# A change to a kernel

A Trainium2 kernel in raw Bass. Each change is traced through the code before it is run; then its result is given, and at the end why.

## The inputs

From the reference program:

~~~python
D_MODEL = 1024
BATCH = 1
SEQ = 256
DEPTH = 2
DEC_BATCH = 8
DEC_SEQ = 4
PAST_LEN = 2048
PAGE_SIZE = 128
RET_HEADS = 8
RET_DK = 64
RET_DV = 128
GLA_HEADS = 4
GLA_DK = 128
GLA_DV = 256
GLA_GATE_RANK = 16
GLA_GATE_NORM = 16.0
RWKV_HEADS = 16
RWKV_HD = 64
RWKV_W = RWKV_HEADS * RWKV_HD
RWKV_DECAY_RANK = 64
RWKV_A_RANK = 64
RWKV_GATE_RANK = 128
RWKV_GN_EPS = 64e-5
D_FF = 2816
N_EXPERTS = 8
TOP_K = 2
N_BRANCH = 3
CHUNK = 64
ROPE_BASE = 10000.0
EPS = 1e-6
RET_PROJ = 2 * RET_HEADS * RET_DK + 2 * RET_HEADS * RET_DV
GLA_PROJ = 2 * GLA_HEADS * GLA_DK + 2 * GLA_HEADS * GLA_DV + GLA_GATE_RANK
RWKV_PROJ = 3 * RWKV_W + RWKV_DECAY_RANK + RWKV_A_RANK + RWKV_GATE_RANK
MERGE_COLS = N_BRANCH * D_MODEL
IN_COLS = RET_PROJ + GLA_PROJ + RWKV_PROJ + MERGE_COLS
kernel_name = 'hybrid_retention_rwkv7_gla_decoder_step'
~~~

The reference program's inputs, by name, type and shape:

~~~text
x_prompt: float32 [1, 256, 1024]
x_sample: float32 [8, 4, 1024]
state_ret: float32 [2, 8, 8, 64, 128]
state_gla: float32 [2, 8, 4, 128, 256]
state_rwkv: float32 [2, 8, 16, 64, 64]
state_shift: float32 [2, 8, 3328]
norm_mix: float32 [2, 1024]
norm_ffn: float32 [2, 1024]
w_in: float32 [2, 1024, 12560]
gla_gk_up: float32 [2, 16, 512]
gla_gk_bias: float32 [2, 512]
gla_norm_w: float32 [2, 256]
rwkv_mu: float32 [2, 3328]
rwkv_w0: float32 [2, 1024]
rwkv_w_up: float32 [2, 64, 1024]
rwkv_a0: float32 [2, 1024]
rwkv_a_up: float32 [2, 64, 1024]
rwkv_g_up: float32 [2, 128, 1024]
rwkv_kk_scale: float32 [2, 1024]
rwkv_ka: float32 [2, 1024]
rwkv_rk: float32 [2, 16, 64]
rwkv_ln_w: float32 [2, 1024]
rwkv_ln_b: float32 [2, 1024]
w_branch: float32 [2, 3, 1024, 1024]
w_out: float32 [2, 1024, 1024]
ffn_w1: float32 [1, 1024, 2816]
ffn_w3: float32 [1, 1024, 2816]
ffn_w2: float32 [1, 2816, 1024]
moe_router: float32 [1, 1024, 8]
moe_w1: float32 [1, 8, 1024, 2816]
moe_w3: float32 [1, 8, 1024, 2816]
moe_w2: float32 [1, 8, 2816, 1024]
norm_final: float32 [1024]
~~~

## The kernel

This version passes the check below. Parts that the changes do not touch are left out, as marked.

~~~python
from contextlib import ExitStack, contextmanager
import numpy as np
import concourse.bass as bass
from concourse import mybir
F32 = mybir.dt.float32
U32 = mybir.dt.uint32
U8 = mybir.dt.uint8
ALU = mybir.AluOpType
ACT = mybir.ActivationFunctionType
D = 1024
DEPTH = 2
NP = 256
NB, NT = 8, 4
NS = NB * NT
T = NP + NS
# ... lines 16 to 18 left out
RET_H, RET_DK, RET_DV = 8, 64, 128
GLA_H, GLA_DK, GLA_DV, GLA_RANK = 4, 128, 256, 16
# ... lines 21 to 26 left out
NE = 8
CAP, LAST_CAP, LARGE = 88, 76, 4
FIXED = NE - 1
PASS_OF_RANK = (0, 1, 2, 3, 4, 5, 6, 7)
OVERFLOWS = 7
# ... lines 32 to 41 left out
STREAM = ((3, 8), (GLA_H, 6), (GLA_H, 6), (KT, 4), (2, 8), (1, 8))
# ... lines 43 to 48 left out
RW_ORDER = tuple(range(6 * i, 6 * i + 6) for i in range(GLA_H))
# ... lines 50 to 55 left out
HALF = T // 2
PAIRS_UP, PAIRS_DOWN = KT // 2, FT // 2
FF_SLABS = UP_SLABS + DOWN_SLABS
V_MIX, V_FFN, V_GKB, V_GNW, V_MU, V_W0, V_A0, V_KKS, V_KA, V_RK, V_LNW, V_LNB, NV = (
# ... lines 60 to 62 left out
GT = NS // 2
UP = NP + GT + CH
LEVELS64 = LEVELS[:-1]
def constants():
# ... lines 67 to 86 left out
    dif = i[None, :] - i[:, None]
# ... lines 88 to 131 left out
    first, first_x, second = m[0][rows, :CH], m[0].T[rows, :CH], m[1][rows, :CH]
    m += [x[rows, :CH] for x in m[:len(LEVELS64)]] + [x.T[rows, :CH] for x in m[:len(LEVELS64)]]
    m += [first_x, first_x, first_x & sample, (first & sample)[:, :GT], (second & sample)[:, :GT]]
    row, tok = rows[:, None], np.arange(GT)[None, :]
# ... lines 136 to 141 left out
class Signals:
    def __init__(self, nc, phase):
        self.nc, self.phase, self.sems = nc, phase, {}
    def __call__(self, name):
        if name not in self.sems:
            self.sems[name] = self.nc.alloc_semaphore(name=f"{self.phase}_{name}")
# ... lines 148 to 151 left out
        sig = Signals(nc, name)
        with nc.Block() as block:
            yield block, sig
def rep(ap, axis, n):
    shape = list(ap.shape)
    return ap.unsqueeze(axis).to_broadcast(shape[:axis] + [n] + shape[axis:])
def wide(ap, n):
    return ap.to_broadcast(list(ap.shape[:-1]) + [n])
def build(nc, xT_in, w_mix, w_lora, w_rank, w_gkup, vec_in, vecf_in, router_in, w_ff, s_ret, s_gla, s_rw,
# ... lines 161 to 166 left out
    proj = sb("proj", [128, 24, T])
# ... lines 168 to 172 left out
    vec = sb("vec", [128, NV])
# ... lines 174 to 179 left out
    work = sb("work", [128, WORK])
    psum = nc.alloc_psum_tensor("psum", [128, 8 * 512], F32)
# ... lines 182 to 202 left out
    def grant(eng, *sems, by=1):
        for sem in sems:
            eng.sem_inc(sem, by)
# ... lines 206 to 244 left out
    SAMPLE = slice(NP, T)
# ... lines 246 to 251 left out
    ROW = 1 + NP + (NT + 1) * NB
    class Kept:
        def __init__(self):
            w = Work()
            self.cum, self.shin, self.shout = w(4, T), w(RW_SLABS, NB), w(RW_SLABS, 1 + NB)
# ... lines 257 to 261 left out
    def rw_slab(n):
        if n in RW_ORDER[0]:
            return merged[:, 2 + RW_ORDER[0].index(n), :]
        return proj[:, rw_place(n), :]
    y_rw = [rw_slab(KT + j) for j in range(KT)]
# ... lines 267 to 296 left out
    def load_first_group(sp, p, start=0):
        before = STREAM[p - 1][1] if p else 0
        for s in range(start, STREAM[p][1]):
            if p:
                sp.wait_ge(slab_done, slabs_before(layer, p) - before + min(s + 1, before))
# ... lines 302 to 311 left out
    def load_ff_slab(sp, e, j, s, done, n=KT):
# ... lines 313 to 326 left out
    def flat(ap):
        return ap.rearrange("p n t -> p (n t)")
# ... lines 329 to 344 left out
    def seven_products(pe, sig, q, side, a1, a2, sums, xsums, h, ready=lambda k: None, last_free=lambda: None,
                       sums_done=None, begun=0):
# ... lines 347 to 383 left out
    def combine(dve, sig, q, side, done, c, first):
        two = lambda b: b[:, 0:2 * HALF].rearrange("p (n t) -> p n t", n=2)
        dve.wait_ge(sig("first"), q + 1)
        nc.vector.tensor_tensor(c[:, 0:5:4, :], two(FIRST[side]), rep(first, 1, 2), ALU.add).then_inc(sig("u2"), 1)
# ... lines 388 to 394 left out
    def low_rank_products(pe, sig, squares, after, arrived=lambda k: None):
        for k in range(KT):
# ... lines 397 to 401 left out
            if k == after:
# ... lines 403 to 408 left out
    def input_scale(act, sig, lnv):
        act.wait_ge(sig("in_sum"), 1)
        nc.scalar.activation(lnv, SUM_PS[:, 0:T], ACT.Ln, scale=1.0 / D, bias=eps).then_inc(sig("in_lnv"), 1)
        act.wait_ge(sig("in_lnv"), 1)
        nc.scalar.activation(in_scale, lnv, ACT.Exp, scale=-0.5).then_inc(sig("in_rs"), 1)
    def weigh(k):
        return nc.vector.tensor_scalar(unscaled[:, k, :], xT[:, k, :], vec[:, V_MIX + k:V_MIX + k + 1], None, ALU.mult)
# ... lines 416 to 426 left out
    def fill_row(row, kept, slab, r, ps):
        tail = row[:, r, 1 + NP:ROW].rearrange("p (b t) -> p b t", t=NT + 1)
        nc.scalar.activation(row[:, r, 1:1 + NP], ps[:, 0:NP], ACT.Copy)
        nc.scalar.activation(tail[:, :, 1:], ps[:, SAMPLE].rearrange("p (b t) -> p b t", t=NT), ACT.Copy)
        nc.scalar.activation(tail[:, :, 0:1], kept.shin[:, slab, :].unsqueeze(2), ACT.Copy)
        nc.scalar.activation(kept.shout[:, slab, 0:1], ps[:, NP - 1:NP], ACT.Copy)
        return nc.scalar.activation(kept.shout[:, slab, 1:1 + NB], ps[:, NP + NT - 1:T:NT], ACT.Copy)
    def mix_row(dve, sig, n, row, step, mu, out):
        nc.vector.tensor_tensor(step[:, 0:ROW - 1], row[:, 0:ROW - 1], row[:, 1:ROW],
                                ALU.subtract).then_inc(sig("step"), 1)
        dve.wait_ge(sig("step"), n + 1)
        nc.vector.scalar_tensor_tensor(out=out[:, 0:NP], in0=step[:, 0:NP], scalar=mu,
                                       in1=row[:, 1:1 + NP], op0=ALU.mult, op1=ALU.add)
        tail = slice(1 + NP, ROW)
        nc.vector.scalar_tensor_tensor(
            out=out[:, SAMPLE].rearrange("p (b t) -> p b t", t=NT),
            in0=step[:, tail].rearrange("p (b t) -> p b t", t=NT + 1)[:, :, 0:NT], scalar=mu,
            in1=row[:, tail].rearrange("p (b t) -> p b t", t=NT + 1)[:, :, 1:],
            op0=ALU.mult, op1=ALU.add).then_inc(sig("mixed"), 1)
# ... lines 446 to 448 left out
    def retention(nc, block, sig, layer, projected):
# ... lines 450 to 459 left out
        st = w(NB, RET_DV)
# ... lines 461 to 466 left out
        B = bank
        late_wsum = w(4, PAIRS_UP * 128)
        spare = Work(flat(y_gla[:, :, :]))
# ... lines 470 to 479 left out
        def _(sp):
            def pair(i, load_next):
                sp.wait_ge(sig("stored"), i * 32 + 32)
                sp.dma_start(st, s_ret[layer, i]).then_inc(sig("state"), 16)
                sp.wait_ge(sig("fin"), i + 1)
                sp.dma_start(ret_p[layer, i], fin).then_inc(sig("stored"), 16)
                sp.wait_ge(sig("stS"), i * 2 + 2)
                sp.dma_start(ret_s[layer, i], st).then_inc(sig("stored"), 16)
                load_next()
            grant(sp, sig("stored"), by=32)
# ... lines 490 to 494 left out
        def _(pe):
            pe.wait_ge(projected("evacuated"), 4)
            pe.wait_ge(projected("taken"), 11)
            pe.wait_ge(projected("kept"), 1)
            with pe.Fori(0, PAIRS) as i:
# ... lines 500 to 547 left out
                nc.tensor.matmul(B[0][:, 0:T], cst("swap"), proj[:, i, :], start=True, stop=True)
                nc.tensor.matmul(B[1][:, 0:T], cst("swap"), proj[:, i + 4, :], start=True,
# ... lines 550 to 555 left out
                for h in range(2):
                    mm = nc.tensor.transpose(B[3][0:NS, 128 * h:128 * h + 128], vst[:, h, SAMPLE], ident)
# ... lines 558 to 562 left out
                nc.tensor.transpose(B[4][0:NS, 256:384], kr[:, SAMPLE], ident).then_inc(sig("kT"), 1)
# ... lines 564 to 567 left out
                for h in range(2):
                    mm = nc.tensor.matmul(B[h][0:NS, SAMPLE], heads_of(kr, h)[:, SAMPLE],
                                          heads_of(qr, h)[:, SAMPLE], start=True, stop=True)
# ... lines 571 to 581 left out
                for h in range(2):
                    in_halves(B[h][:, 0:128], vtok[:, 0, h, :], att[:, h, 0, :], start=True, stop=True)
                    in_halves(B[h][:, SAMPLE], vtokS[0:NS, h, :], attS[0:NS, h, :], start=True, stop=False)
                gla(3)
                for b in range(NB):
                    for h in range(2):
                        for c in range(2):
                            nc.tensor.matmul(heads_of(B[h], c)[:, NP + NT * b:NP + NT * b + NT],
                                             heads_of(st, h)[:, b, 64 * c:64 * c + 64],
                                             heads_of(qd, h)[:, 128 + NT * b:128 + NT * b + NT], start=False,
# ... lines 592 to 599 left out
                mm.then_inc(sig("o_ps"), 1)
# ... lines 601 to 620 left out
        def _(act):
            grant(act, sig("evac"), by=6)
            with act.Fori(0, PAIRS) as i:
                def take_first(r):
                    act.wait_ge(sig("first_ps"), i * 3 + r + 1)
                    nc.scalar.activation(firsts[r], fill_bank(r, 0)[:, 2 * HALF:3 * HALF], ACT.Copy).then_inc(sig("first"), 1)
                def evacuate(r):
# ... lines 628 to 630 left out
                    if r == 0:
                        nc.scalar.activation(proj[:, i, :], flat(c[:, 0:2, :]), ACT.Copy,
                                             scale=GLA_DK ** -0.5).then_inc(sig("evac"), 1)
                        nc.scalar.activation(proj[:, i + 4, :], flat(c[:, 2:4, :]), ACT.Copy).then_inc(sig("evac"), 1)
                    else:
                        nc.scalar.activation(proj[:, bass.ds(i * 2 + 8 * r, 2), :],
# ... lines 637 to 639 left out
                nc.scalar.activation(vst, proj[:, bass.ds(i * 2 + 8, 2), :], ACT.Copy).then_inc(sig("vst"), 1)
                nc.scalar.activation(gate, proj[:, bass.ds(i * 2 + 16, 2), :], ACT.Copy).then_inc(sig("gate"), 1)
# ... lines 642 to 651 left out
                act.wait_ge(sig("o_ps"), i + 1)
# ... lines 653 to 659 left out
                for h in range(2):
                    ins = nc.scalar.activation(lnv[:, h, :], B[2 + 3 * h][:, 0:T], ACT.Ln, scale=1.0 / RET_DV, bias=eps)
                ins.then_inc(sig("ln"), 1)
                act.wait_ge(sig("ln"), i + 1)
                nc.scalar.activation(rs, lnv, ACT.Exp, scale=-0.5).then_inc(sig("rs"), 1)
# ... lines 665 to 667 left out
        def _(dve):
            grant(dve, sig("y"), sig("taken"))
            tt = nc.vector.tensor_tensor
            two = lambda b: b[:, 0:2 * HALF].rearrange("p (n t) -> p n t", n=2)
            with dve.Fori(0, PAIRS) as i:
# ... lines 673 to 684 left out
                def take_x(r):
                    c = quads[r]
                    dve.wait_ge(sig("evac"), i * 6 + 2 * r + 2)
                    dve.wait_ge(sig("first"), i * 3 + r + 1)
                    tt(c[:, 0:5:4, :], two(fill_bank(r, 0)), rep(firsts[r], 1, 2), ALU.add).then_inc(sig("u2"), 1)
                def take_y(r):
                    c = quads[r]
                    dve.wait_ge(sig("u2"), i * 3 + r + 1)
                    dve.wait_ge(sig("middle_ps"), i * 3 + r + 1)
                    tt(c[:, 5:7, :], two(fill_bank(r, 1)), rep(c[:, 4, :], 1, 2), ALU.add).then_inc(sig("u34"), 1)
                    dve.wait_ge(sig("u34"), i * 3 + r + 1)
                    tt(c[:, 3, :], fill_bank(r, 1)[:, 0:HALF], c[:, 6, :], ALU.add).then_inc(sig("y_taken"), 1)
# ... lines 697 to 702 left out
                nc.vector.tensor_tensor(c1[:, 0, :], proj[:, i, :], cst("qcos"), ALU.mult)
                nc.vector.tensor_tensor(c1[:, 1, :], proj[:, i + 4, :], cst("kcos"), ALU.mult)
# ... lines 705 to 711 left out
                take_x(0)
                sums(1)
                take_y(0)
                dve.wait_ge(sig("kT"), i + 1)
                nc.vector.tensor_tensor(ktok, B[4][:, 0:256].rearrange("p (t h d) -> p t h d", t=2, h=2),
                                        rep(wide(cst("kdecP")[:, bass.ds(i * 2, 2)].unsqueeze(2), 64), 1, 2), ALU.mult)
                nc.vector.tensor_tensor(ktokS[0:NS], B[4][0:NS, 256:384].rearrange("p (h d) -> p h d", h=2),
                                        wide(cst("kdecS")[0:NS, bass.ds(i * 2, 2)].unsqueeze(2), 64),
# ... lines 720 to 722 left out
                for h in range(2):
                    nc.vector.tensor_tensor(att[:, h], B[h][:, 0:NP].rearrange("p (t q) -> p t q", t=2),
                                            rep(dmP[:, i * 2 + h, :], 1, 2), ALU.mult)
                    ins = nc.vector.tensor_tensor(attS[0:NS, h, :], B[h][0:NS, SAMPLE], dmS[0:NS, i * 2 + h, :],
# ... lines 727 to 729 left out
                nc.vector.tensor_tensor(kseq[0:NS], rep(ktokS[0:NS].rearrange("p h d -> p (h d)"), 1, NB),
                                        wide(cst("inseq")[0:NS].unsqueeze(2), 128), ALU.mult).then_inc(sig("kseq"), 1)
                take_x(1)
                sums(2)
                take_y(1)
# ... lines 735 to 741 left out
                for n in range(2):
                    nc.vector.scalar_tensor_tensor(out=st[:, 4 * n:4 * n + 4, :], in0=st[:, 4 * n:4 * n + 4, :],
                                                   scalar=cdec[:, i, 1:2],
                                                   in1=B[3 + n][:, :].rearrange("p (b d) -> p b d", b=4),
                                                   op0=ALU.mult, op1=ALU.add).then_inc(sig("stS"), 1)
# ... lines 747 to 749 left out
                take_x(2)
                take_y(2)
                dve.wait_ge(sig("rs"), i + 1)
                dve.wait_ge(sig("on"), i + 1)
                nc.vector.tensor_tensor(y_ret[:, bass.ds(i * 2, 2), :], c1, rs,
                                        ALU.mult).then_inc(sig("y"), 1)
                take_z(2)
    def gated_linear(nc, block, sig, layer, retained):
# ... lines 758 to 764 stand in the diff
        vtok, vtokS = w(2, 256), w(256)
        ktok, ktokS, kseq = w(2, 128), w(128), w(2, 128)
# ... lines 767 to 773 stand in the diff
        rest_wsum = lora_w[:, :, :].rearrange("p k n -> p (k n)")[:, 512:2048].rearrange("p (i m) -> p i m", i=3)
        last_wsum = flat(merged[:, 0:2, :])[:, 0:PAIRS_UP * 128].unsqueeze(1)
        inputs = [hT[:, k, :] for k in range(KT)]
# ... lines 777 to 782 stand in the diff
            return list(sum_tiles(rest_wsum, 3, 4)) + list(sum_tiles(last_wsum, 1, 4))
        def fill_bank(p, fill):
            return B[6 + (p + fill) % 2]
        def slabs_of_pair(p):
# ... lines 787 to 790 left out
        def q(i):
            return proj[:, i, :]
        def k(i):
            return proj[:, i + 4, :]
        def v(i, h):
            return proj[:, 2 * i + 8 + h, :]
        def gate(i):
            return proj[:, 2 * i + 16:2 * i + 18, :]
        def columns(L):
            return T if LEVELS[L - 1] <= 2 else NP
        def buffer(i, L):
            return ((NL - 1) * i + L - 1) % 2
# ... lines 803 to 805 left out
        def _(sp):
            def next_slab(i, s):
                if i + 1 < GLA_H:
                    sp.wait_ge(slab_done, i * 6 + (slabs_before(layer, S_RW) + s + 1))
                    sp.dma_start(ring[:, s], w_mix[layer, (i + 1) * 6 + (BASE[S_RW] + s)]).then_inc(slab_in[s], 16)
            for i in range(GLA_H):
# ... lines 812 to 815 left out
                sp.dma_start(st, s_gla[layer, i]).then_inc(sig("state"), 16)
                if i == 1:
                    for n in range(2):
                        load_rank(sp, layer, n)
                for s in range(5):
                    next_slab(i, s)
                if i == GLA_H - 1:
# ... lines 823 to 829 stand in the diff
            sp.dma_start(shift_out[layer], kept.shout).then_inc(sig("stored"), 16)
            sp.wait_ge(sig("stored"), GLA_H * 32 + 16)
        @block.tensor
        def _(pe):
# ... lines 834 to 878 left out
            blocks = row_products()
            def rw(n):
                for _ in range(n):
                    next(blocks, None)
# ... lines 883 to 889 stand in the diff
                    pe.wait_ge(sig("att"), NL * i + L - 1)
                elif i:
                    pe.wait_ge(sig("o"), 2 * i - 1 + L)
                for t in range(2):
                    c = slice(128 * t, 128 * t + 128)
                    last = in_halves(B[L % 2][:, c], kk[:, c], qq[:, c], start=True, stop=True)
                if L == 0 or LEVELS[L - 1] <= 2:
                    last = mm(B[L % 2][0:NS, 256:288], kk[:, SAMPLE], qq[:, SAMPLE], start=True, stop=True)
# ... lines 898 to 904 stand in the diff
            def values_to_tokens(i):
                if i:
                    pe.wait_ge(sig("ln"), i)
                for t in range(2):
                    for h in range(2):
                        transpose(B[2][:, 256 * t + 128 * h:][:, 0:128], v(i, h)[:, 128 * t:128 * t + 128], ident)
                for h in range(2):
                    for r in range(4):
                        last = mm(B[3][NS * r:NS * r + NS, 128 * h:128 * h + 128], v(i, h)[:, SAMPLE], ident,
# ... lines 914 to 925 left out
            def output(i, h):
# ... lines 927 to 933 left out
                in_halves(ob[:, SAMPLE], vtokS[0:NS, f], attS[0:NS, :], start=True, stop=False)
                for b in range(NB):
                    n = slice(NP + NT * b, NP + NT * b + NT)
                    for c in range(2):
                        mm(heads_of(ob, c)[:, n], st[:, b, 128 * h + 64 * c:128 * h + 64 * c + 64], qb[:, n],
                           start=False, stop=(b == NB - 1))
                in_halves(ob[:, 128:256], vtok[:, 1, f], att[:, 1, :], start=True, stop=False)
                in_halves(ob[:, 128:256], mid[:, f], qb[:, 128:256], start=False, stop=True).then_inc(sig("o_ps"), 1)
# ... lines 942 to 952 left out
            for i in range(GLA_H):
# ... lines 954 to 970 left out
            square_sum(GLA_H - 1)
# ... lines 972 to 976 left out
        def _(act):
            ac, cp = nc.scalar.activation, ACT.Copy
            def factors(i, L):
                act.wait_ge(sig("dif"), (NL - 1) * i + L)
                s = LEVELS[L - 1]
                d, f = (x[:, buffer(i, L), 0:columns(L)].rearrange("p (n c s) -> p n c s", c=2, s=s) for x in (dif, fac))
                ac(f[:, :, 0, :], d[:, :, 0, :], ACT.Exp, scale=-1.0)
                ac(f[:, :, 1, :], d[:, :, 1, :], ACT.Exp).then_inc(sig("fac"), 1)
            def decays(i):
                act.wait_ge(sig("dend"), i + 1)
                e = eend[:, i % 2]
                ac(eb, cum[:, i, :], ACT.Exp)
                ac(fend, dend, ACT.Exp)
                ac(e[:, 0:2], cum[:, i, 127:256:128], ACT.Exp)
# ... lines 991 to 999 stand in the diff
                    act.wait_ge(sig("u2"), p)
                ac(first_product, fill_bank(p, 0)[:, 2 * HALF:3 * HALF], cp).then_inc(sig("first"), 1)
            def rstd(i):
                act.wait_ge(sig("ss"), i + 1)
                ac(lnv, B[2][:, 0:T], ACT.Ln, scale=1.0 / GLA_DV, bias=eps).then_inc(sig("ln"), 1)
                act.wait_ge(sig("ln"), i + 1)
                ac(rs, lnv, ACT.Exp, scale=-0.5).then_inc(sig("rs"), 1)
# ... lines 1007 to 1017 left out
            def take_output(i):
                if i:
                    act.wait_ge(sig("y"), i)
                for h in range(2):
                    act.wait_ge(sig("o_ps"), 2 * i + h + 1)
                    ac(o[:, h, :], B[h][:, 0:T], cp)
                    ac(osq[:, h, :], B[h][:, 0:T], ACT.Square).then_inc(sig("o"), 1)
            act.wait_ge(sig("zero_col"), 1)
# ... lines 1026 to 1046 stand in the diff
                if i + 1 < GLA_H:
                    factors(i + 1, 1)
                rw_row(i, 2)
# ... lines 1050 to 1055 stand in the diff
        @block.gpsimd
        def _(pool):
            pool.wait_ge(retained("evac"), 6 + RET_H // 2 * 6)
            nc.gpsimd.tensor_copy(copied, xsum_kept).then_inc(sig("copied"), 1)
        @block.vector
        def _(dve):
            tt, stt, pred = nc.vector.tensor_tensor, nc.vector.scalar_tensor_tensor, nc.vector.copy_predicated
            def distance(i, L):
                n = (NL - 1) * i + L
                if n > 2:
                    dve.wait_ge(sig("fac"), n - 2)
                s = LEVELS[L - 1]
                cc = cum[:, i, 0:columns(L)].rearrange("p (n c) -> p n c", c=2 * s)
                tt(dif[:, buffer(i, L), 0:columns(L)].rearrange("p (n c) -> p n c", c=2 * s), cc,
                   wide(cc[:, :, s - 1:s], 2 * s), ALU.subtract).then_inc(sig("dif"), 1)
            def distance_to_end(i):
                if i:
                    dve.wait_ge(sig("eb"), i)
                for a, n, m in ((0, 128, 2), (NP, NT, NB)):
# ... lines 1075 to 1077 left out
            def scale_keys(i):
# ... lines 1079 to 1081 left out
                tt(kend[:, 0:NP], k(i)[:, 0:NP], fend[:, 0:NP], ALU.mult)
                tt(copies(kend[:, NP:]), rep(k(i)[:, SAMPLE], 1, 4), rep(fend[:, SAMPLE], 1, 4),
                   ALU.mult).then_inc(sig("kend"), 1)
                tt(qb, q(i), eb, ALU.mult).then_inc(sig("qb"), 1)
# ... lines 1086 to 1093 stand in the diff
                dve.wait_ge(sig("scores"), NL * i + L + 1)
                if L == 0:
                    if i:
                        dve.wait_ge(sig("o_ps"), 2 * i)
# ... lines 1098 to 1101 left out
                else:
                    dve.wait_ge(sig("att"), NL * i + L)
                    mask = level_mask(LEVELS[L - 1])
                    if LEVELS[L - 1] <= 2:
                        pred(attS[0:NS], mask[0:NS, 0:NS], ps[0:NS, 256:288])
# ... lines 1107 to 1117 stand in the diff
            def final_state(i):
                dve.wait_ge(sig("mid"), i + 1)
                dve.wait_ge(sig("fin_ps"), i + 1)
                if i:
                    dve.wait_ge(sig("stored"), i * 32)
                stt(out=fin, in0=mid, scalar=eend[:, i % 2, 1:2], in1=B[3][:, 256:512], op0=ALU.mult,
                    op1=ALU.add).then_inc(sig("fin"), 1)
            def outer_sums(p):
                pair_arrived(dve, p)
                s1, s2, s3, s4 = row_sums(p)
                a1, a2 = slabs_of_pair(p)
                tt(s1, a2[:, 0:4], a2[:, 4:8], ALU.add).then_inc(sig("wsum"), 1)
                tt(s3, a1[:, 0:4], a2[:, 0:4], ALU.subtract).then_inc(sig("wsum"), 1)
# ... lines 1131 to 1135 left out
                dve.wait_ge(sig("wsum"), 4 * p + 3)
                if p == 1:
                    dve.wait_ge(sig("copied"), 1)
                tt(s4, a1[:, 4:8], s2, ALU.subtract).then_inc(sig("wsum"), 1)
# ... lines 1140 to 1148 stand in the diff
                dve.wait_ge(sig("middle_ps"), p + 1)
                tt(quad[:, 5:7, :], two(fill_bank(p, 1)), rep(quad[:, 4, :], 1, 2), ALU.add).then_inc(sig("u34"), 1)
                dve.wait_ge(sig("u34"), p + 1)
                tt(quad[:, 3, :], fill_bank(p, 1)[:, 0:HALF], quad[:, 6, :], ALU.add).then_inc(sig("y_taken"), 1)
# ... lines 1153 to 1164 stand in the diff
                    last = stt(out=o[:, h, :], in0=o[:, h, :], scalar=vec[:, V_GNW + h:V_GNW + h + 1], in1=rs,
                               op0=ALU.mult, op1=ALU.mult)
                last.then_inc(sig("on"), 1)
                dve.wait_ge(sig("on"), i + 1)
                if i == GLA_H - 1:
# ... lines 1170 to 1177 stand in the diff
            outer_sums(0)
            inner_sums(0)
            for i in range(GLA_H):
                p = 3 * i
                for L in range(NL):
                    if L + 2 < NL:
                        distance(i, L + 2)
                    take(i, L)
# ... lines 1186 to 1211 stand in the diff
                    if L == 7:
                        take_z(p + 1)
                        inner_sums(p + 2)
# ... lines 1215 to 1231 stand in the diff
            rw_mix(GLA_H - 1, 4)
            rw_mix(GLA_H - 1, 5)
            norm(GLA_H - 1)
    def rwkv(nc, block, sig, layer, joined):
# ... lines 1236 to 1244 left out
        eend, dend = w(4 + NB), w(4 + NB)
# ... lines 1246 to 1251 left out
        MT, Sm, Qe, S = w(3, CH), w(3, CH), w(3, CH), w(4, CH)
        dgm = w(3, CH)
        fin = w(CH)
        st, s0m, s0d = w(NB, CH), w(NB, CH), w(NB, CH)
# ... lines 1256 to 1258 left out
        sw, a, kk, kk2, lnk, rsk = r_(T), r_(T), r_(T), r_(T), r_(T), r_(T)
        cum, u1, knew, kka, rk = r_(T), kk2, r_(T), lnk, r_(T)
        dif, dex, e_in, e_out, e_ex = r_(T), u1, r_(T), r_(T), r_(T)
# ... lines 1262 to 1266 left out
        SAMPLE_OUT = psum[:, 512 * 2 + NP:512 * 2 + NP + 2 * (512 + GT)].rearrange(
# ... lines 1268 to 1284 left out
        def window(g, first=0):
            return slice(NP + GT * g - first, NP + GT * g - first + CH)
        def chunks(ap):
            return ap[:, 0:NP].rearrange("p (c s) -> p c s", s=CH)
        def seqs(ap):
            return ap[:, NP:T].rearrange("p (b s) -> p b s", s=NT)
# ... lines 1291 to 1296 left out
        def _(sp):
            for i in range(KT):
# ... lines 1299 to 1303 left out
                sp.dma_start(st, s_rw[layer, i]).then_inc(sig("state"), 16)
# ... lines 1305 to 1312 left out
        def _(pe):
# ... lines 1314 to 1393 left out
            def values_to_tokens(i):
                v = rw_slab(2 * KT + i)
# ... lines 1396 to 1518 left out
            def output_state(i):
# ... lines 1520 to 1524 left out
                last.then_inc(sig("o_ps"), 1)
# ... lines 1526 to 1601 left out
        def _(act):
            cp = ACT.Copy
            def ac(out, in_, func, **kw):
                return nc.scalar.activation(out, in_, func, **kw)
            def sigmoids(i):
# ... lines 1607 to 1611 left out
                ac(sw, LORA_W[:, 0:T], ACT.Sigmoid, bias=vec[:, V_W0 + i:V_W0 + i + 1])
                ac(a, LORA_A[:, 0:T], ACT.Sigmoid, bias=vec[:, V_A0 + i:V_A0 + i + 1]).then_inc(sig("sw"), 1)
# ... lines 1614 to 1621 left out
            def key_scale(i):
# ... lines 1623 to 1626 left out
                ac(rsk, lnk, ACT.Exp, scale=-0.5).then_inc(sig("rsk"), 1)
            def decays(i):
                act.wait_ge(sig("dif"), i + 1)
                ac(e_in, dif, ACT.Exp, scale=-KAPPA)
                ac(e_out, dif, ACT.Exp, scale=KAPPA)
                ac(e_ex, dex, ACT.Exp, scale=-KAPPA).then_inc(sig("e"), 1)
                ac(eend, dend, ACT.Exp, scale=-KAPPA).then_inc(sig("eend"), 1)
                m, d = emid[i % 2], edec[i % 2]
                ac(m[:, 0:4], cum[:, CH // 2 - 1:NP:CH], ACT.Exp, scale=-KAPPA)
                ac(m[:, 4:], cum[:, NP + 1:T:NT], ACT.Exp, scale=-KAPPA)
                ac(d[:, 0:4], cum[:, CH - 1:NP:CH], ACT.Exp, scale=-KAPPA)
                ac(d[:, 4:], cum[:, NP + NT - 1:T:NT], ACT.Exp, scale=-KAPPA).then_inc(sig("ec"), 1)
# ... lines 1639 to 1654 left out
            def outputs(i):
                act.wait_ge(sig("o_ps"), i + 1)
# ... lines 1657 to 1662 left out
            def rstd(i):
# ... lines 1664 to 1666 left out
                ac(rs, lnv, ACT.Exp, scale=-0.5).then_inc(sig("rs"), 1)
# ... lines 1668 to 1670 left out
            decays(0)
            take_at(0)
            for i in range(KT):
# ... lines 1674 to 1693 left out
                if more:
                    decays(i + 1)
# ... lines 1696 to 1703 left out
        def _(dve):
            tt, stt, ts = nc.vector.tensor_tensor, nc.vector.scalar_tensor_tensor, nc.vector.tensor_scalar
# ... lines 1706 to 1709 left out
            def col(v, i):
                return vec[:, v + i:v + i + 1]
            def keys(i):
                then(ts(kk, rw_slab(KT + i), col(V_KKS, i), None, ALU.mult), "kk", i + 1)
                tt(kk2, kk, kk, ALU.mult).then_inc(sig("kk2"), 1)
            def cumulate(i):
                dve.wait_ge(sig("sw"), i + 1)
                then(nc.vector.tensor_tensor_scan(cum, keep64, sw, 0.0, ALU.mult, ALU.add), "cum", i + 1)
                for part_of, n, c0, lo, hi in ((chunks, CH, CH // 2 - 1, 0, 4), (seqs, NT, 1, 4, 4 + NB)):
                    cc = part_of(cum)
                    tt(part_of(dif), cc, wide(cc[:, :, c0:c0 + 1], n), ALU.subtract)
                    last = tt(dend[:, lo:hi].unsqueeze(2), cc[:, :, n - 1:n], cc[:, :, c0:c0 + 1], ALU.subtract)
                then(last, "dif0", i + 1)
            def new_keys(i):
                dve.wait_ge(sig("kk_ps"), i + 1)
                then(ts(u1, a, col(V_KA, i), oneka[:, i:i + 1], ALU.mult, ALU.add), "u1", i + 1)
                then(tt(knew, rw_slab(KT + i), u1, ALU.mult), "knew", i + 1)
                tt(dex, dif, sw, ALU.subtract).then_inc(sig("dif"), 1)
                stt(out=rk, in0=knew, scalar=col(V_RK, i), in1=rw_slab(i), op0=ALU.mult,
                    op1=ALU.mult).then_inc(sig("rk"), 1)
            def bonus_of(i):
                v = rw_slab(2 * KT + i)
# ... lines 1732 to 1734 left out
            def unit_keys(i):
                dve.wait_ge(sig("rsk"), i + 1)
                then(tt(kk, kk, rsk, ALU.mult), "kkn", i + 1)
                then(tt(kka, kk, a, ALU.mult), "kka", i + 1)
            def scale_by_decay(i):
                at_rt = ar[i % 2]
                dve.wait_ge(sig("e"), i + 1)
                stt(out=at_rt[:, 0, 0:T], in0=kk, scalar=-1.0, in1=e_ex, op0=ALU.mult, op1=ALU.mult)
                then(tt(bt[:, 0:T], kka, e_out, ALU.mult), "ab", i + 1)
                tt(kt[:, 0:T], knew, e_out, ALU.mult)
                then(tt(at_rt[:, 1, 0:T], rw_slab(i), e_in, ALU.mult), "rkt", i + 1)
            def to_chunk_end(i):
                dve.wait_ge(sig("eend"), i + 1)
                for n, (src, dst) in enumerate(((bt, bh), (kt, kh))):
                    tt(chunks(dst), chunks(src), wide(eend[:, 0:4].unsqueeze(2), CH), ALU.mult)
                    last = tt(bk[:, :, NS * n:NS * n + GT].rearrange("p g (b t) -> p g b t", t=NT),
                              src[:, NP:T].rearrange("p (g b t) -> p g b t", g=2, t=NT),
                              wide(eend[:, 4:].rearrange("p (g b) -> p g b", g=2).unsqueeze(3), NT), ALU.mult)
                last.then_inc(sig("hat"), 1)
            def decayed_states(i):
# ... lines 1755 to 1758 left out
                tt(s0m, st, wide(emid[i % 2][:, 4:].unsqueeze(2), CH), ALU.mult)
                tt(s0d, st, wide(edec[i % 2][:, 4:].unsqueeze(2), CH), ALU.mult).then_inc(sig("s0d"), 1)
                tt(dgm, rep(eye64, 1, 3), wide(edec[i % 2][:, 1:4].unsqueeze(2), CH), ALU.mult).then_inc(sig("dgm"), 1)
                for g in range(2):
                    places = arseq[:, 4 * CH * g:4 * (CH * g + CH + NT)].rearrange("p (b x) -> p b x", b=4)[:, :, 0:2 * GT]
                    last = copy(places.rearrange("p b (m x) -> p b m x", m=2)[:, :, :, 0:NT],
                                ar[i % 2][:, :, group(g)].rearrange("p m (b t) -> p b m t", t=NT))
# ... lines 1766 to 1792 left out
            def sequence_keys(i):
                dve.wait_ge(sig("ktok"), i + 1)
                tt(bkseq.rearrange("p b h s -> p b (h s)"), rep(ktok[:, 4:6].rearrange("p h s -> p (h s)"), 1, NB // 2),
                   wide(cst("ingroup").unsqueeze(2), 2 * CH), ALU.mult).then_inc(sig("seq"), 1)
# ... lines 1797 to 1828 left out
                dve.sem_inc(sig("S"), 1)
# ... lines 1830 to 1916 left out
    def mix_out(nc, block, sig, layer, delta, joined):
# ... lines 1918 to 1933 left out
        quad, first_product = spare(2, 7, HALF), spare(2, HALF)
# ... lines 1935 to 1938 left out
        mixed = [merged[:, k, :] for k in range(KT)]
# ... lines 1940 to 1943 left out
        def _(sp):
            load_group(sp, S_RW_OUT, 1)
            load_first_group(sp, S_OUT)
            if dense:
                for j in range(FF_SLABS):
                    load_ff_slab(sp, 0, j, j % RING, FF0 + j - RING + 1, dense_slab_width(j))
                    if j == UP_SLABS:
                        sp.wait_ge(sig("normed"), KT)
                        sp.dma_start(vec[:, :], vec_in[layer + 1]).then_inc(sig("next_vec"), 16)
# ... lines 1953 to 1960 left out
        def _(pe):
            def logits(k):
                if k == 0:
                    pe.wait_ge(sig("router"), 1)
                pe.wait_ge(sig("mixed"), k + 1)
# ... lines 1966 to 2052 left out
        def _(act):
            ac = nc.scalar.activation
            def square(n):
                act.wait_ge(sig("mixed"), n + 1)
# ... lines 2057 to 2062 left out
            for q in range(JOIN_PAIRS):
# ... lines 2064 to 2066 left out
                ac(first_product[:, q % 2, :], FIRST[(q + 1) % 2][:, 2 * HALF:3 * HALF], ACT.Copy).then_inc(joined("first"), 1)
                if q < BRANCH0:
                    act.wait_ge(joined("taken"), q + 1)
                    ac(gates(q + 1), flat(quad[:, q % 2, 0:4, :]), ACT.Sigmoid).then_inc(sig("gate"), 2)
# ... lines 2071 to 2076 left out
            ac(lnv, SUM[:, 0:T], ACT.Ln, scale=1.0 / D, bias=eps).then_inc(sig("lnv"), 1)
            act.wait_ge(sig("lnv"), 1)
            ac(rs, lnv, ACT.Exp, scale=-0.5).then_inc(sig("rs"), 1)
            if dense:
                for q in range(FT + KT // 2):
# ... lines 2082 to 2084 left out
                    ac(first_product[:, q % 2, :], FIRST[q % 2][:, 2 * HALF:3 * HALF], ACT.Copy).then_inc(sig("first"), 1)
# ... lines 2086 to 2097 left out
        def _(dve):
            tt, stt = nc.vector.tensor_tensor, nc.vector.scalar_tensor_tensor
            def add_slab(n, src):
                tt(xT[:, n % KT, :], xT[:, n % KT, :], src, ALU.add).then_inc(sig("mixed"), 1)
# ... lines 2102 to 2119 left out
            def merge_pair(q):
# ... lines 2121 to 2123 left out
                tt(flat(part), flat(quad[:, q % 2, 0:4, :]), gates(r), ALU.mult).then_inc(sig("part"), 1)
# ... lines 2125 to 2130 left out
            def add_out(q):
                r = q - OUT0
                dve.wait_ge(joined("taken"), q + 1)
                tt(flat(xT[:, 2 * r:2 * r + 2, :]), flat(xT[:, 2 * r:2 * r + 2, :]), flat(quad[:, q % 2, 0:4, :]),
                   ALU.add).then_inc(sig("mixed"), 2)
# ... lines 2136 to 2150 left out
            def add_pair(q):
# ... lines 2152 to 2158 left out
                for k in range(2 * q, 2 * q + 2):
                    dve.wait_ge(sig("mixed"), KT + k + 1)
# ... lines 2161 to 2226 left out
    def experts(nc, block, sig, layer, merge, rs):
# ... lines 2228 to 2240 left out
        npass, end, first = w(NE), w(NE), w(NE)
        beyond, turns = w(3, NE), w(3, NE)
        before, ctlf = w(OVERFLOWS + 1, NE), w(FIXED + OVERFLOWS + 2)
# ... lines 2244 to 2469 left out
        def _(act):
# ... lines 2471 to 2504 left out
            for i in range(2):
# ... lines 2506 to 2508 left out
                if i == 0:
                    act.wait_ge(sig("dif"), 1)
# ... lines 2511 to 2526 left out
            ac(lnv, SUM[:, 0:T], ACT.Ln, scale=1.0 / D, bias=eps).then_inc(sig("lnv"), 1)
            act.wait_ge(sig("lnv"), 1)
            ac(lgn, lnv, ACT.Exp, scale=-0.5).then_inc(sig("rs"), 1)
        @block.vector
        def _(dve):
            tt, ts, stt = nc.vector.tensor_tensor, nc.vector.tensor_scalar, nc.vector.scalar_tensor_tensor
# ... lines 2533 to 2538 left out
            def flat(x):
                return x.rearrange("p c i -> p (c i)")
# ... lines 2541 to 2554 left out
            tt(ex, best[:, :, 1], best[:, :, 0], ALU.subtract).then_inc(sig("dif"), 1)
            dve.wait_ge(sig("dif"), 1)
# ... lines 2557 to 2633 left out
            def choose(p, f):
                if f == 2:
                    equal().then_inc(sig("pick"), 1)
                elif f == 3:
                    dve.wait_ge(sig("pick"), count(p, 5, 1))
                    tt(pick.rearrange("p c i n -> p (c i) n"), pick.rearrange("p c i n -> p (c i) n"),
                       column_of(flat(gate2), CAP), ALU.mult).then_inc(sig("pick"), 1)
# ... lines 2641 to 2686 left out
    def project_in(nc, block, sig, layer):
        kept = Kept()
# ... lines 2689 to 2693 left out
        row, step = w(2, ROW), w(2, ROW)
        sq = w(2, T)
        spare = Work(flat(y_gla[:, :, :]))
        quad, first_product = spare(2, 7, HALF), spare(2, HALF)
# ... lines 2698 to 2700 left out
        first = layer == 0
# ... lines 2702 to 2706 left out
        def _(sp):
            if first:
                for k in range(0, KT, 2):
                    sp.dma_start(xT[:, k:k + 2, :], xT_in[:, k:k + 2, :]).then_inc(sig(f"x{k}"), 16)
                    if k == 0:
                        sp.dma_start(vec[:, :], vec_in[0]).then_inc(sig("vec"), 16)
# ... lines 2713 to 2715 left out
                sp.dma_start(kept.shin, s_shift[layer]).then_inc(sig("shift"), 16)
                load_first_group(sp, S_RET)
                sp.dma_start(table[:, FRONT:], table_in[:, FRONT:]).then_inc(sig("table"), 16)
            if not first:
                sp.dma_start(kept.shin, s_shift[layer]).then_inc(sig("shift"), 16)
# ... lines 2721 to 2730 left out
        def _(pe):
# ... lines 2732 to 2743 left out
            for p in range(PAIRS):
# ... lines 2745 to 2747 left out
                seven_products(pe, sig, p, p % 2, ring[:, 2 * p % RING], ring[:, (2 * p + 1) % RING],
                               sum_tiles(in_sums[:, p % 2], 4, 4), xsum_in, h,
                               lambda k: p == 0 and first and pe.wait_ge(sig("scaled"), k // PAIRS_UP + 1),
# ... lines 2751 to 2760 left out
        def _(act):
            ac, cp = nc.scalar.activation, ACT.Copy
            def take_first(p):
# ... lines 2764 to 2766 left out
                ac(first_product[:, p % 2, :], FIRST[p % 2][:, 2 * HALF:3 * HALF], cp).then_inc(sig("first"), 1)
            def evacuate(p, func=cp):
                act.wait_ge(sig("taken"), p + 1)
                ac(flat(proj[:, 2 * p:2 * p + 2, :]), flat(quad[:, p % 2, 0:4, :]), func).then_inc(sig("evacuated"), 1)
# ... lines 2771 to 2779 left out
            act.wait_ge(sig("zero_col"), 1)
            for s in range(NLORA):
                act.wait_ge(sig("low"), s + 1)
                fill_row(row, kept, 24 + s, s, low[:, s, :]).then_inc(sig("row"), 1)
# ... lines 2784 to 2801 left out
            for p in range(3, 2 * RING // 2):
                evacuate(p)
                take_first(p + 1)
                if p == 4:
                    act.wait_ge(sig("xsum"), 4)
                    ac(flat(merged[:, :, :]), flat(y_ret[:, :, :]), cp).then_inc(sig("kept"), 1)
            act.wait_ge(sig("mixed"), NLORA)
# ... lines 2809 to 2816 left out
        def _(dve):
            tt, stt, ts = nc.vector.tensor_tensor, nc.vector.scalar_tensor_tensor, nc.vector.tensor_scalar
            def mix(s):
                dve.wait_ge(sig("row"), s + 1)
# ... lines 2821 to 2830 left out
            nc.vector.memset(row[:, :, 0:1], 0.0).then_inc(sig("zero_col"), 1)
            if first:
                for k in range(KT):
                    dve.wait_ge(sig("square"), k + 1)
                    if k == 0:
                        nc.vector.tensor_copy(sqacc, sq[:, 0, :]).then_inc(sig("added_square"), 1)
                        dve.wait_ge(sig("vec"), 16)
# ... lines 2838 to 2862 left out
            stt(out=neg, in0=z, scalar=-1.0, in1=z, op0=ALU.mult, op1=ALU.min).then_inc(sig("neg"), 1)
# ... lines 2864 to 2898 left out
def kernel(**inputs):
# ... lines 2900 to 2949 left out
    vec = np.concatenate([feat(a[k]) for k in ("norm_mix", "norm_ffn", "gla_gk_bias", "gla_norm_w")]
# ... lines 2951 to 2989 left out
~~~

## The check

Each version is built for the chip and then run in the instruction-level simulator with its race detector on. The run must end, and the outputs must be finite and agree with the reference within bounds. A version can fail by a data race, a semaphore race, a deadlock, NaN or inf, wrong values, a read of memory that it has not written, or a refusal by the build. The simulator fills memory that was never written with NaN and refuses most reads of bytes that still belong to an earlier tile.

## Change 1, to the kernel above

~~~diff
--- before.py
+++ after.py
@@ -758,7 +758,7 @@
         w = Work()
         kept = Kept()
         w.at, cum = kept.end, kept.cum
-        dif, fac, ql, kl = w(2, T), w(2, T), w(2, T), w(2, T)
+        dif, fac, qkl = w(2, T), w(2, T), w(2, 2, T)
         dend, fend, eb, qb = w(T), w(T), w(T), w(T)
         kend = w(NP + 128)
         eend = w(2, 2 + NB)
@@ -767,7 +767,7 @@
         att, attS = w(2, 128), w(32)
         mid, fin, st = w(256), w(256), w(NB, 256)
         o, osq, lnv, rs = w(2, T), w(2, T), w(T), w(T)
-        row, step = w(2, ROW), w(2, ROW)
+        last_step, keep_share = w(2, T), w(GLA_H * 6)
         quad, copied = w(7, HALF), w(4, PAIRS_UP, HALF)
         first_product = y_gla[:, KT - 1, 0:HALF]
         ring_wsum = flat(ring[:, 6:8].rearrange("p s k n -> p s (k n)")).rearrange("p (i m) -> p i m", i=4)
@@ -777,6 +777,7 @@
         B = bank
         NL = len(LEVELS) + 1
         PAIRS = GLA_H * 3
+        STATES = psum[:, 512 * 2:512 * 6].rearrange("p (r s) -> p r s", r=4)
         def row_sums(p):
             if p % 2 == 0:
                 return list(sum_tiles(ring_wsum, 4, 4))
@@ -823,7 +824,7 @@
                     load_first_group(sp, S_SIDE)
                 sp.wait_ge(sig("fin"), i + 1)
                 sp.dma_start(gla_p[layer, i], fin).then_inc(sig("stored"), 16)
-                sp.wait_ge(sig("stS"), i * NB + NB)
+                sp.wait_ge(sig("stS"), i * 2 + 2)
                 sp.dma_start(gla_s[layer, i], st).then_inc(sig("stored"), 16)
                 next_slab(i, 5)
             sp.wait_ge(sig("row"), GLA_H * 6)
@@ -883,7 +884,7 @@
             def scores(i, L):
                 if L:
                     pe.wait_ge(sig("lev"), (NL - 1) * i + L)
-                    kk, qq = kl[:, buffer(i, L), :], ql[:, buffer(i, L), :]
+                    kk, qq = qkl[:, buffer(i, L), 1, :], qkl[:, buffer(i, L), 0, :]
                 else:
                     kk, qq = k(i), q(i)
                 if L >= 2:
@@ -898,7 +899,7 @@
                 last.then_inc(sig("scores"), 1)
             def square_sum(i):
                 pe.wait_ge(sig("o"), 2 * i + 2)
-                pe.wait_ge(sig("stS"), NB * i + NB)
+                pe.wait_ge(sig("stS"), 2 * i + 2)
                 for h in range(2):
                     last = in_halves(B[2][:, 0:T], ones, osq[:, h, :], start=(h == 0), stop=(h == 1))
                 last.then_inc(sig("ss"), 1)
@@ -991,9 +992,22 @@
                 ac(e[:, 2:2 + NB], cum[:, i, NP + NT - 1:T:NT], ACT.Exp).then_inc(sig("eb"), 1)
             def rw_row(i, j):
                 act.wait_ge(sig("taken"), i * 3 + j // 2 + 1)
-                act.wait_ge(sig("mixed"), i * 6 + j + 1)
-                c = j % 2
-                fill_row(row, kept, RW_ORDER[i][j], c, flat(quad[:, 2 * c:2 * c + 2, :])).then_inc(sig("row"), 1)
+                if i * 6 + j >= 2:
+                    act.wait_ge(sig("mixed"), i * 6 + j - 1)
+                c, slab = j % 2, RW_ORDER[i][j]
+                mu = vec[:, V_MU + slab:V_MU + slab + 1]
+                new = flat(quad[:, 2 * c:2 * c + 2, :])
+                before, after = (x[:, SAMPLE].rearrange("p (b t) -> p b t", t=NT) for x in (last_step[:, c], new))
+                ac(last_step[:, c, 1:NP], new[:, 0:NP - 1], cp, scale=mu)
+                ac(before[:, :, 1:], after[:, :, 0:NT - 1], cp, scale=mu)
+                ac(before[:, :, 0:1], kept.shin[:, slab, :].unsqueeze(2), cp, scale=mu)
+                ac(kept.shout[:, slab, 0:1], new[:, NP - 1:NP], cp)
+                ac(kept.shout[:, slab, 1:1 + NB], new[:, NP + NT - 1:T:NT], cp).then_inc(sig("row"), 1)
+            def decay_states(i):
+                act.wait_ge(sig("o_ps"), 2 * i + 2)
+                for b in range(NB):
+                    last = ac(st[:, b, :], st[:, b, :], cp, scale=eend[:, i % 2, 2 + b:3 + b])
+                last.then_inc(sig("decayed"), 1)
             def take_first(p):
                 act.wait_ge(sig("first_ps"), p + 1)
                 if p:
@@ -1026,21 +1040,21 @@
             factors(0, 1)
             for i in range(GLA_H):
                 factors(i, 2)
-                decays(i)
                 if i:
                     rw_row(i - 1, 4)
                     rw_row(i - 1, 5)
                 factors(i, 3)
                 take_first(3 * i)
+                decays(i)
+                factors(i, 4)
                 if i:
                     rstd(i - 1)
-                factors(i, 4)
                 take_values(i)
                 factors(i, 5)
                 take_keys(i)
-                factors(i, 6)
                 rw_row(i, 0)
                 rw_row(i, 1)
+                factors(i, 6)
                 factors(i, 7)
                 take_first(3 * i + 1)
                 take_middle(i)
@@ -1050,6 +1064,7 @@
                 rw_row(i, 3)
                 take_output(i)
                 take_first(3 * i + 2)
+                decay_states(i)
             rw_row(GLA_H - 1, 4)
             rw_row(GLA_H - 1, 5)
             rstd(GLA_H - 1)
@@ -1086,8 +1101,8 @@
             def level_keys(i, L):
                 dve.wait_ge(sig("fac"), (NL - 1) * i + L)
                 b, cols = buffer(i, L), columns(L)
-                tt(ql[:, b, 0:cols], q(i)[:, 0:cols], fac[:, b, 0:cols], ALU.mult)
-                tt(kl[:, b, 0:cols], k(i)[:, 0:cols], fac[:, b, 0:cols], ALU.mult).then_inc(sig("lev"), 1)
+                tt(qkl[:, b, :, 0:cols], proj[:, i:i + 5:4, 0:cols], rep(fac[:, b, 0:cols], 1, 2),
+                   ALU.mult).then_inc(sig("lev"), 1)
             def take(i, L):
                 ps = B[L % 2]
                 both = ps[:, 0:256].rearrange("p (t q) -> p t q", t=2)
@@ -1107,11 +1122,12 @@
                     pred(att, rep(mask, 1, 2), both).then_inc(sig("att"), 1)
             def rw_mix(i, j):
                 slab = RW_ORDER[i][j]
+                c = j % 2
                 dve.wait_ge(sig("row"), i * 6 + j + 1)
                 if i:
                     dve.wait_ge(sig("vT"), i)
-                mix_row(dve, sig, i * 6 + j + 2, row[:, j % 2], step[:, j % 2], vec[:, V_MU + slab:V_MU + slab + 1],
-                        rw_slab(slab))
+                stt(out=rw_slab(slab), in0=flat(quad[:, 2 * c:2 * c + 2, :]), scalar=keep_share[:, slab:slab + 1],
+                    in1=last_step[:, c], op0=ALU.mult, op1=ALU.add).then_inc(sig("mixed"), 1)
             def sequence_keys(i):
                 dve.wait_ge(sig("ktok"), i + 1)
                 tt(kseq, rep(ktokS, 1, 2), wide(cst("inseq4").unsqueeze(2), 128), ALU.mult).then_inc(sig("kseq"), 1)
@@ -1140,9 +1156,9 @@
             def two(b):
                 return b[:, 0:2 * HALF].rearrange("p (n t) -> p n t", n=2)
             def take_x(p):
+                dve.wait_ge(sig("first"), p + 1)
                 if p:
-                    dve.wait_ge(sig("row"), 2 * p)
-                dve.wait_ge(sig("first"), p + 1)
+                    dve.wait_ge(sig("mixed"), 2 * p)
                 tt(quad[:, 0:5:4, :], two(fill_bank(p, 0)), rep(first_product, 1, 2), ALU.add).then_inc(sig("u2"), 1)
             def take_y(p):
                 dve.wait_ge(sig("u2"), p + 1)
@@ -1153,12 +1169,11 @@
             def take_z(p):
                 dve.wait_ge(slab_done, slabs_before(layer, S_RW) + 2 * p + 2)
                 tt(quad[:, 1:3, :], two(fill_bank(p, 2)), quad[:, 5:7, :], ALU.add).then_inc(sig("taken"), 1)
-            def new_states(i, sequences):
+            def new_states(i, n):
                 dve.wait_ge(sig("stS_ps"), i + 1)
-                for b in sequences:
-                    n, r = divmod(b, 4)
-                    stt(out=st[:, b, :], in0=st[:, b, :], scalar=eend[:, i % 2, 2 + b:3 + b],
-                        in1=B[2 + r][:, 256 * n:256 * n + 256], op0=ALU.mult, op1=ALU.add).then_inc(sig("stS"), 1)
+                dve.wait_ge(sig("decayed"), i + 1)
+                tt(st[:, 4 * n:4 * n + 4, :], st[:, 4 * n:4 * n + 4, :], STATES[:, :, 256 * n:256 * n + 256],
+                   ALU.add).then_inc(sig("stS"), 1)
             def norm(i):
                 dve.wait_ge(sig("rs"), i + 1)
                 for h in range(2):
@@ -1170,8 +1185,9 @@
                     dve.wait_ge(retained("evac"), 6 + RET_H // 2 * 6)
                 tt(y_gla[:, 2 * i:2 * i + 2, :], o, gate(i), ALU.mult).then_inc(sig("y"), 1)
             dve.wait_ge(retained("y"), RET_H // 2 + 1)
-            nc.vector.memset(row[:, :, 0:1], 0.0).then_inc(sig("zero_col"), 1)
-            grant(dve, sig("mixed"), sig("step"), by=2)
+            nc.vector.memset(last_step[:, :, 0:1], 0.0).then_inc(sig("zero_col"), 1)
+            nc.vector.tensor_scalar(keep_share, vec[:, V_MU:V_MU + GLA_H * 6], -1.0, 1.0, ALU.mult, ALU.add).then_inc(sig("shares"), 1)
+            dve.wait_ge(sig("shares"), 1)
             distance(0, 1)
             distance_to_end(0)
             level_keys(0, 1)
@@ -1186,26 +1202,26 @@
                     if L + 2 < NL:
                         level_keys(i, L + 2)
                     if L == 0:
+                        outer_sums(p + 1)
+                    if L == 1:
                         if i:
                             rw_mix(i - 1, 4)
-                        outer_sums(p + 1)
-                    if L == 1:
+                            rw_mix(i - 1, 5)
+                        take_x(p)
                         scale_keys(i)
-                        take_x(p)
                     if L == 2:
+                        take_y(p)
                         if i:
-                            rw_mix(i - 1, 5)
                             norm(i - 1)
-                        take_y(p)
                     if L == 3:
                         take_z(p)
                         inner_sums(p + 1)
                     if L == 4:
                         rw_mix(i, 0)
+                        rw_mix(i, 1)
                         outer_sums(p + 2)
                     if L == 5:
                         take_x(p + 1)
-                        rw_mix(i, 1)
                     if L == 6:
                         sequence_keys(i)
                         take_y(p + 1)
@@ -1215,17 +1231,17 @@
                 if i + 1 < GLA_H:
                     distance(i + 1, 1)
                 final_state(i)
-                rw_mix(i, 2)
                 if i + 1 < GLA_H:
                     level_keys(i + 1, 1)
                     distance_to_end(i + 1)
+                rw_mix(i, 2)
+                rw_mix(i, 3)
                 take_x(p + 2)
-                rw_mix(i, 3)
                 if i + 1 < GLA_H:
                     outer_sums(p + 3)
-                new_states(i, range(4))
                 take_y(p + 2)
-                new_states(i, range(4, NB))
+                new_states(i, 0)
+                new_states(i, 1)
                 if i + 1 < GLA_H:
                     inner_sums(p + 3)
                 take_z(p + 2)
~~~

### Trace

1. The diff in order.
   - `ql`, `kl` become `qkl = w(2, 2, T)`, with the same word count.
   - `row, step` (4·ROW words) become `last_step` (2·T) and `keep_share` (24).
   - `STATES` views PSUM banks 2–5.
   - The SP and PE waits on `stS` go from 8 per head to 2 per head.
   - `scores` reads `qkl`.
   - `rw_row` is rewritten on ScalarE, and `decay_states` with semaphore `decayed` is new.
   - ScalarE order: `decays`, `rstd`, `factors(i,4)` and `factors(i,6)` move, and `decay_states(i)` ends each trip.
   - `level_keys` becomes one instruction and `rw_mix` one `stt`. `take_x` waits `mixed` instead of `row`. `new_states` becomes two wide adds.
   - The `grant` of `mixed` and `step` goes, and `shares` is new.
   - VectorE order: mixes, `take_x`, `take_y`, `norm` and `scale_keys` move.

2. Space. T = 256+32 = 288 and ROW = 1+256+40 = 297. Old: 4·297 = 1188 words. New: 576+24 = 600. The phase shrinks by 588 words, so `quad` and `copied` slide down. Could they land on bytes that retention still uses? `copied` is written by GpSimd after `retained("evac")` ≥ 30, the last evacuation of the last pair. That comes after the `y` product, since `take_z(2)` follows it on VectorE. VectorE begins with `dve.wait_ge(retained("y"), RET_H // 2 + 1)`. Retention's offsets are left out, so this rests on no printed address.

3. Arithmetic of the mix. Old: `step = prev - cur`, out = mu·step + cur. New: `last_step = mu·prev` and `keep_share = 1 - mu`, so out = (1-mu)·cur + mu·prev, the same. Prompt columns 1..255 take `new[:, 0:NP - 1]`, and column 0 is the memset zero, for both values of c. Sample columns 1..3 of each sequence take 0..2, and column 0 takes `kept.shin`. All 288 columns are written before `row`. `keep_share` is indexed by slab 0..23 (`RW_ORDER` is 6i..6i+5), matches `V_MU + slab`, and is written before `dve.wait_ge(sig("shares"), 1)`. `zero_col` is awaited by ScalarE before the loop.

4. Counts of `mixed` without the grant. Old `rw_row` waited 6i+j+1 with 2 granted, which is 6i+j-1 real mixes. New: `act.wait_ge(sig("mixed"), i * 6 + j - 1)` for index ≥ 2, the same. Index 2 waits for 1, so mix 0 has released `last_step[0]`. Index 23 waits for 22, so mix 21 has released buffer 1.

5. `quad` is now read by the mix itself. Could `take_x(p)` overwrite it early? It waits `mixed` ≥ 2p. p=1: 2, mixes (0,0) and (0,1), issued at L=4, with `take_x(1)` at L=5. p=2: 4, and (0,2), (0,3) stand before `take_x(p + 2)`. p=3: 6, and (0,4), (0,5) come at L=1 of i=1, just before `take_x(p)`. p=11: 22, through (3,3). Each mix waits `row`, so the ScalarE copies of `quad` are finished too. No self-block and no unguarded overwrite.

6. Does ScalarE deadlock against VectorE? Take i=1.
   - L=0: `distance(1,2)` permits `factors(1,2)`. Then `rw_row(0,4)` needs `taken` 3 and `mixed` 3, and `rw_row(0,5)` needs `mixed` 4, all from trip 0.
   - L=1: `distance(1,3)` precedes `level_keys(1,3)`, and `factors(1,3)` follows those rows. `take_first(3)` needs `u2` 3, from `take_x(2)`. `take_x(3)` then proceeds. `decays(1)` needs `dend` 2, issued in trip 0, and serves `scale_keys`.
   - L=2: `distance(1,4)` waits `fac` 9. `factors(1,4)` then runs, followed by `rstd(0)`. `norm(0)` waits `rs` 1.
   - L=4: `level_keys(1,6)` needs `factors(1,6)`, now behind `rw_row(1,0)` and `rw_row(1,1)`. Those need `taken` 4 (`take_z(3)` at L=3) and `mixed` 5 and 6 (complete at L=1).
   - L=5: `take_first(4)` follows `factors(1,7)`, whose distance opens L=5.
   
   On these two queues the order is consistent.

7. TensorE as third party. `values_to_tokens(i)` waits `ln` ≥ i, now behind `factors(i,4)`, hence behind VectorE's L=1 work. If it stood before `scores(i, 1)`, the engines would lock. Likewise `take_x(p)` now precedes `scale_keys`, so the first product must not stand behind a wait on `kend`. The TensorE loop, lines 954 to 970, is left out. The printed lines show no such cycle.

8. End of a trip. VectorE: `final_state`, `level_keys(i+1,1)`, mixes 2 and 3, `take_x(p + 2)`, sums, `take_y`, `new_states`. ScalarE: `factors(i+1,1)`, rows 2 and 3, `take_output`, `take_first(3i+2)`, `decay_states`. Row 3 needs `mixed` 6i+2, `take_output` needs `y` i from L=2, and `take_first` needs `u2` 3i+2. `decay_states` waits `o_ps` 2i+2, which TensorE supplies. At i=3 the `factors` and sums of the next head are skipped on both sides, and the tails agree: rows 4 and 5 then `rstd`, mixes 4 and 5 then `norm`.

9. `st`. TensorE reads `st` for `o_ps`, so scaling after `o_ps` 2i+2 is after its reads, and the load precedes those reads. VectorE's add waits `decayed` i+1. `eend[i % 2]` was written by `decays(i)`; `eb` → `qb` → `o_ps` orders it, and `decays(i+1)` uses the other half. The store waits `stS` 2i+2. Two increments per head match both printed waits.

10. `STATES`. Row r of the view is bank 2+r, with columns 256n..256n+255. Old b = 4n+r read the same place, and `st[:, 4n:4n+4]` has r innermost over sequences. One PSUM input and one SBUF input meet the limit in the Trainium skill's PSUM page, that a VectorE instruction takes at most one tensor input from PSUM. Does any engine enter banks 2–5 early? `square_sum` writes bank 2 only after `stS` 2i+2, and `ln` follows that.

11. `level_keys`. `proj[:, i:i + 5:4]` gives slabs i and i+4, q then k. `scores` takes index 1 as `kk` and 0 as `qq`, matching. All inputs span 128 partitions. Buffer parity is unchanged.

12. Operands. A per-partition scale on a ScalarE Copy: the Trainium skill's ScalarE page gives scale as an immediate or a `[128,1]` pointer, and a plain copy as its work. The builder's handling of Copy with a pointer scale is not printed.

13. Moved mixes. For i≥1, `rw_slab` goes through the unseen `rw_place`; the `vT` wait remains. `norm(i-1)` at L=2, which reads `gate(i-1)`, still precedes `rw_mix(i,0)` at L=4 on VectorE in either layout.

14. Weighing. No printed line yields a fault. The riskiest new access is the mix reading `quad` directly, closed by `dve.wait_ge(sig("mixed"), 2 * p)`. Next is the in-place scaling of `st`, closed by `o_ps` and `decayed`. Among what remains is the hidden TensorE order of step 7, which could give a deadlock. The forecast is that the version should pass.

Verdict before the run: it passes the check (chance of passing: 79 in 100).

### Result

The version passed the check. It also gave the right result on a Trainium2 chip.

## Why change 1 passed

A near version failed with a data race:

~~~text
RaceCondition: Single-core race (core 0)
WRITE(work) without proper synchronization with prior op READ(work) which is DVE instruction #370, but this WRITE is only synchronized with DVE instructions through #365.
[cut]
~~~

From that version to this one:

~~~diff
--- before.py
+++ after.py
@@ -1158,4 +1158,6 @@
             def take_x(p):
                 dve.wait_ge(sig("first"), p + 1)
+                if p:
+                    dve.wait_ge(sig("mixed"), 2 * p)
                 tt(quad[:, 0:5:4, :], two(fill_bank(p, 0)), rep(first_product, 1, 2), ALU.add).then_inc(sig("u2"), 1)
             def take_y(p):
~~~

The place most likely to break is the reuse of `quad`. `rw_mix` now reads it directly (`in0=flat(quad[:, 2 * c:2 * c + 2, :])`), and `take_x` writes `quad[:, 0:5:4, :]`, slabs 0 and 4. With c = 0 the mix reads slabs 0 and 1, so slab 0 is shared.

`dve.wait_ge(sig("mixed"), 2 * p)` keeps this right. Before `take_x(p)`, 2p mixes have been issued: 2 at p = 1, 4 at p = 2, 22 at p = 11. The wait makes them complete. Each mix also waited on `row`, so ScalarE's reads of `quad` are covered.

The near version differs only by lacking this wait. Its message names a WRITE to `work` after a READ by DVE #370, with synchronization only through #365. The pair is likely a c = 0 mix and `take_x`; the trip is not named. `first` did not supply the order.

In the earlier kernel the mix read `row` and `step`, and `take_x` waited on `row` for ScalarE's reads.

The deciding rule comes from the message: program order on the queue does not count, so the write needs a wait covering the read. The Trainium skill's VectorE page measures a same-engine read-after-write as unsafe; it gives no such measurement for this write-after-read. The near version on the chip: not run.

The trace in hindsight. Step 5 decided it: it asked whether `take_x(p)` could overwrite `quad` early and closed that with `mixed` ≥ 2p, recounted correctly for p = 1, 2, 3 and 11. It did not narrow the overlap to slab 0, which among the mixes only those with c = 0 read.



Step 7 rested on the left-out TensorE loop, step 2 on unprinted addresses, step 12 on unprinted builder handling of a Copy with a pointer scale, and step 13 on the unseen `rw_place`. The pass settles, for this program in the simulator, the deadlock doubt of step 7 and the build doubt of step 12. The separate chip run gave the right result.

To carry over. When a change drops a staging copy so that a VectorE instruction reads a reused buffer directly, check that a wait or an explicit drain that covers every earlier reader stands before the next VectorE writer of those slabs, for example a wait on the reader's own semaphore with a count that is already issued.
